# A change to a kernel

A Trainium2 kernel in raw Bass. Each change is traced through the code before it is run; then its result is given, and at the end why.

## The inputs

From the reference program:

~~~python
D_MODEL = 1024
BATCH = 1
SEQ = 512
DEPTH = 2
N_EVEN = (DEPTH + 1) // 2
N_ODD = DEPTH // 2
EPS = 1e-6
NEG_INF = -1e30
Q_BLOCK = 128
FOX_WIDTH = D_MODEL // 2
FOX_HEAD_DIM = 64
FOX_HEADS = FOX_WIDTH // FOX_HEAD_DIM
SC_WIDTH = D_MODEL - FOX_WIDTH
SC_GROUPS = SC_WIDTH // 64
SC_K = 3
AB_IN = 3 * FOX_WIDTH + FOX_HEADS + 3 * SC_WIDTH
LRU_WIDTH = D_MODEL
LRU_BW = 256
LRU_BLOCKS = LRU_WIDTH // LRU_BW
RG_CONV_K = 4
RG_C = 8.0
RG_MIN_RAD = 0.9
RG_MAX_RAD = 0.999
MEM_LEN = 256
MEM_HEADS = 4
MEM_HEAD_DIM = D_MODEL // MEM_HEADS
D_FF = ((8 * D_MODEL // 3 + 255) // 256) * 256
D_MIX = D_MODEL
POOL_WIDTH = D_MIX // 4
POOL_WINDOWS = (2, 4, 8, 16)
POOL_GROUP_DIM = POOL_WIDTH // len(POOL_WINDOWS)
NSA_WIDTH = D_MIX - POOL_WIDTH
N_Q_HEADS = 8
HEAD_DIM = NSA_WIDTH // N_Q_HEADS
N_KV_GROUPS = 2
HEADS_PER_GROUP = N_Q_HEADS // N_KV_GROUPS
KV_WIDTH = N_KV_GROUPS * HEAD_DIM
N_BRANCHES = 3
CMP_STRIDE = 16
CMP_BLOCK = 2 * CMP_STRIDE
SLC_BLOCK = 64
WINDOW = 512
def setup_inputs(seed=0):
    out = dict(first_inputs(seed))
    for name, value in second_inputs(seed + 1).items():
        if name != "x":
            out[name + "_2"] = value
    return out
def setup_inputs(seed=0):
    import zlib
    import numpy as np
    out = dict(_drawn_inputs(seed))
    spreads = {}
    factors = {'g_mix_post': 2.668,
     'g_cross_pre': 3.039,
     'g_cross_post': 2.722,
     'g_ffn_pre': 2.776,
     'g_ffn_post': 3.911,
     'c_conv_b': 3.164,
     'c_b_a': 39.359,
     'c_b_i': 8.0,
     'pool_scale_2': 22.623,
     'cmp_pos_k_2': 90.331,
     'cmp_k_w1_2': 2.841,
     'cmp_k_w2_2': 2.874,
     'cmp_pos_v_2': 33.072,
     'ln1_b_2': 3.445,
     'b_gate_2': 2.855}
    for name, (base, spread) in spreads.items():
        noise = np.random.default_rng([zlib.crc32(name.encode()), seed]).standard_normal(out[name].shape)
        drawn = base * np.exp(spread * noise) if base else spread * noise
        out[name] = jnp.asarray(drawn.astype(out[name].dtype))
    for name, factor in factors.items():
        out[name] = (out[name] * factor).astype(out[name].dtype)
    return out
~~~

## The kernel

This version passes the check below. Parts that the changes do not touch are left out, as marked.

~~~python
from contextlib import ExitStack
import numpy as np
import concourse.bass as bass
from concourse import mybir
F32 = mybir.dt.float32
F32R = mybir.dt.float32r
BF16 = mybir.dt.bfloat16
ALU = mybir.AluOpType
ACT = mybir.ActivationFunctionType
AX = mybir.AxisListType
S = 512
D = 1024
# ... lines 13 to 26 left out
def shape_constants():
    p = np.arange(128)
    ident = np.eye(128, dtype=np.float32)
# ... lines 30 to 38 left out
    return np.ascontiguousarray(np.concatenate([ident, causal, cmul, cadd, fac], axis=1))
# ... lines 40 to 54 left out
    def __init__(self, sem, by=1):
        self.sem, self.by, self.n, self.points, self.known = sem, by, 0, {}, False
    def up(self, *point):
        self.n += self.by
        self.name(*point)
        return self.by
# ... lines 61 to 65 left out
    def at(self, *point):
        return self.sem, self.points[point] if self.known else self.by
# ... lines 68 to 73 left out
        self.e, self.met = e, {}
    def wait_ge(self, sem, value):
        if self.met.get(sem.name, 0) < value:
            self.met[sem.name] = value
            self.e.wait_ge(sem, value)
# ... lines 79 to 157 left out
def build(nc, T, out):
    with ExitStack() as ctx:
        def sb(name, shape, dt=F32):
            return ctx.enter_context(nc.sbuf_tensor(name, shape, dt))
        def counter(name, by=1):
            return Count(ctx.enter_context(nc.semaphore(name)), by)
        X = sb("X", [128, NT, D])
        HT = sb("HT", [128, 2, NK, S], F32R)
        STG = sb("STG", [128, NSTG, USZ])
        WR = sb("WR", [128, NWR, 2, USZ], F32R)
        BC = sb("BC", [128, 2, D])
        RB = sb("RB", [128, 4096], F32R)
        BIG = sb("BIG", [128, 11264])
        XN = sb("XN", [128, 2, D])
        CST = sb("CST", [128, 536])
        VC = sb("VC", [128, 96])
        CL = sb("CL", [128, 8])
        EPSC = sb("EPSC", [128, 4])
        STAT = sb("STAT", [128, 96])
        PW = sb("PW", [128, 2, 2, 128])
        W2 = sb("W2", [96, 4, 96])
        POS = sb("POS", [96, 4, 32])
        BG = sb("BG", [128, 2, 24])
        GT = sb("GT", [128, NT, 24])
        BF = sb("BF", [8, 1])
        MB = sb("MB", [128, 256], BF16)
        FX = sb("FX", [96, 320])
        CUM = sb("CUM", [8, 512])
        P = ctx.enter_context(nc.psum_tensor("P", [128, 8, 512], F32))
        IDENT = CST[:, 0:128]
        IDB, CAUSB = MB[:, 0:128], MB[:, 128:256]
        CMUL = CST[:, 256:380].rearrange("p (t n) -> p t n", t=NT)
        CADD = CST[:, 380:504].rearrange("p (t n) -> p t n", t=NT)
        FAC = CST[:, 504:536].rearrange("p (i n) -> p i n", i=2)
        mm, ac, ve = counter("matmul_done"), counter("scalar_done"), counter("vector_done")
        pw_zero = counter("pool_weight_zeroed")
# ... lines 194 to 202 stand in the diff
        H4 = lambda z, k: HT[:, z, k, :]
        tbank = lambda s, t, half: 4 + 2 * (t % 2) + half if s in ("fox", "lru") else 2 * t + half
        ybank = lambda t: P[:, 2 * t:2 * t + 2, :]
        tcol = lambda t: slice(t * 128, (t + 1) * 128)
        PB = [BC[:, i // 2, 512 * (i % 2):512 * (i % 2) + 512] for i in range(NP)]
        PTB = [XN[:, i // 2, 512 * (i % 2):512 * (i % 2) + 512] for i in range(NP)]
        RB4 = RB[:, :].rearrange("p (s k n) -> p s k n", s=2, k=4)
        MT = RB[:, :].rearrange("p (s k n) -> p s k n", s=2, k=NK)
        ACTS = BIG[:, :].rearrange("p (f n) -> p f n", f=22)
        F_QA = BIG[:, 0:4096].rearrange("p (h n) -> p h n", h=8)
        F_KA = BIG[:, 4096:8192].rearrange("p (h n) -> p h n", h=8)
        F_V = BIG[:, 8192:10240].rearrange("p (t n) -> p t n", t=NT)
        F_ON = BIG[:, 10240:11264].rearrange("p (a n) -> p a n", a=2)
        F_YB = [F_ON[:, 0, :], F_ON[:, 1, :], PTB[2], PTB[3]]
        F_CW = VC[:, 16:28].rearrange("p (j i) -> p j i", j=3)
        F_C = [BIG[:, 4096 + 2048 * i:4096 + 2048 * i + 512] for i in range(2)]
        F_CU = [BIG[:, 4096 + 2048 * i + 512:4096 + 2048 * i + 1026] for i in range(2)]
        F_AC = [BIG[:, 4096 + 2048 * i + 1028:4096 + 2048 * i + 1540] for i in range(2)]
        X_Q = BIG[:, 0:4096].rearrange("p (k n) -> p k n", k=NK)
        X_K = BIG[:, 4096:6144].rearrange("p (k n) -> p k n", k=NK)
        X_V = BIG[:, 6144:8192].rearrange("p (t n) -> p t n", t=2)
        X_ON = BIG[:, 8192:10240].rearrange("p (a n) -> p a n", a=2)
        L_Y = BIG[:, 0:4096].rearrange("p (k n) -> p k n", k=NK)
        L_UC = BIG[:, 4096:7168].rearrange("p (q j n) -> p q j n", q=3, j=2)
        L_RG = BIG[:, 7168:9216].rearrange("p (i n) -> p i n", i=4)
        L_AG = BIG[:, 9216:11264].rearrange("p (i n) -> p i n", i=4)
        L_TM = XN[:, :, :].rearrange("p a (b n) -> p (a b) n", b=2)
        L_GE = L_TM
        L_UR = RB[:, :].rearrange("p (q s j n) -> p q s j n", q=2, s=2, j=2)
        L_CW = VC[:, 28:60].rearrange("p (j i) -> p j i", j=4)
        L_CB, L_BA, L_BI = VC[:, 60:68], VC[:, 68:76], VC[:, 76:84]
# ... lines 234 to 249 left out
        N_GT = [BC[0:62, 0, 96 * z:96 * z + 96] for z in range(2)]
# ... lines 251 to 290 left out
                         sum=[STAT[:, 16 + 16 * (t % 2) + 8 * br + h:17 + 16 * (t % 2) + 8 * br + h] for h in hs],
                         o=[P[:, N_OB(br) + h // 4, (h % 4) * 96:(h % 4) * 96 + 96] for h in hs],
                         v=[[N_V[:, br, j, (h // 4) * 96:(h // 4) * 96 + 96] for j in range(t + 1)] for h in hs])
                    for t in ORDER["n"] for br in range(2)
                    for hs in (heads_of(t, h0) for h0 in range(0, 8, len(heads_of(t, 0))))]
        items_of = {"fox": fox_items, "x0": cross_items, "x1": cross_items, "n0": nsa_items, "n1": nsa_items}
        s_banks = {"f": (2, 3, 4), "x": (2, 3), "n": (2, 3)}
        t_banks = {"f": (5, 6, 7), "x": (4, 5), "n": (4, 5)}
        last_banks = {"f": (1,), "x": (6, 7), "n": (0, 1)}
        on_parts = {"f": (0, 4, F_ON), "x": (0, 8, X_ON), "n": (2, 6, N_ON)}
        where = {}
        def att_steps(s):
            items = items_of[s]()
            n = len(items)
            later = []
            for i in range(n + 3):
                if 0 <= i - 3 < n and items[i - 3]["last"]:
                    later.append((i + (1 if s == "fox" else 2), i - 3))
                done = [j for at, j in later if at <= i or i == n + 2]
                later = [x for x in later if x[1] not in done]
                yield (i, items[i] if i < n else None, items[i - 2] if 0 <= i - 2 < n else None,
                       items[i - 3] if 0 <= i - 3 < n else None, [items[j] for j in done])
        def end_of(items, j):
            while not items[j]["last"]:
                j += 1
            return j
        def same_heads(items, i):
            return next((j for j in range(i - 1, -1, -1) if set(items[j]["heads"]) & set(items[i]["heads"])), None)
        turned_by_vector = lambda it, j: len(it["heads"]) == 4 or j % 2 == 1
        def nsa_hook(i):
            parts = {"scores": (2, 9, 23, 37), "norm": (3, 10, 24, 38), "turn": (5, 16, 32, 40), "out": (7, 20, 36, 44)}
# ... lines 322 to 335 stand in the diff
                dst = STG[0:p, n % NSTG, 0:k * w].rearrange("p (z k n) -> p z k n", z=len(srcs), k=k // len(srcs))
                for z, src in enumerate(srcs):
                    sp.dma_start(dst[:, z], src).then_inc(landed[n % NSTG].sem, landed[n % NSTG].up())
                landed[n % NSTG].name("unit", n)
            for t in range(NT):
                g.wait_ge(*ve.at("f5", "x", t))
                sp.dma_start(out[0, tcol(t), :], X[:, t, :]).then_inc(stored.sem, stored.up())
            stored.name("out")
            g.wait_ge(*stored.at("out"))
        def gpsimd(po):
            g = Gate(po)
            def gain(i, s, vec):
                src = vec.rearrange("(a n) -> a n", a=1).partition_broadcast(128)
# ... lines 349 to 355 stand in the diff
            g.wait_ge(*pw_zero.at("zero"))
            for o, i in pool_w:
                po.dma_start(o, i).then_inc(small_in.sem, small_in.up())
            small_in.name("all")
            g.wait_ge(*ve.at("positions"))
            po.memset(F_QA[64:128, :, :], 0.0).then_inc(pw_zero.sem, pw_zero.up("zeros_q"))
            g.wait_ge(*pw_zero.at("zeros_q"))
            po.memset(F_QA[64:66, :, :], 1.0).then_inc(pw_zero.sem, pw_zero.up("ones_q"))
            g.wait_ge(*ve.at("fox", "yb", 3))
            po.memset(F_KA[64:128, :, :], 0.0).then_inc(pw_zero.sem, pw_zero.up("zeros_k"))
            g.wait_ge(*pw_zero.at("zeros_k"))
            po.memset(F_KA[64:66, :, :], 1.0).then_inc(pw_zero.sem, pw_zero.up("ones_k"))
            g.wait_ge(*pw_zero.at("ones_k"))
            g.wait_ge(*ve.at("fox", "neg_cum"))
            po.dma_start(F_KA[65:66, :, :], F_QA[0:8, 4, :]).then_inc(cum_in.sem, cum_in.up("k"))
            g.wait_ge(*ve.at("start", "xn", 3))
            memory(0)
            g.wait_ge(*ve.at("fox", "cum"))
            po.dma_start(F_QA[64:65, :, :], CUM[:, :]).then_inc(cum_in.sem, cum_in.up("q"))
            for l in range(2):
                a = ("fox", "lru")[l]
                if l:
                    g.wait_ge(*ve.at("f0", "xn", 3))
                    memory(1)
                    g.wait_ge(*mm.at("mem", 1, "T", 1, 1))
                else:
                    g.wait_ge(*mm.at("fox", "t", len(fox_items()) - 1))
                gain(0, a, T["g_mix_post"][l])
                gain(1, a, T["g_cross_pre"][l])
                g.wait_ge(*mm.at(f"x{l}", "t", 15))
                gain(0, f"x{l}", T["g_cross_post"][l])
                gain(1, f"x{l}", T["g_ffn_pre"][l])
                g.wait_ge(*ve.at(f"x{l}", "x", 3))
                gain(0, f"f{l}", T["g_ffn_post"][l])
                if l == 0:
                    g.wait_ge(*ve.at("x0", "xn", 3))
                    gain(1, "f0", T["g_mix_pre"][1])
            g.wait_ge(*ve.at("x1", "xn", 3))
            for l in range(2):
                for part in range(3):
                    s = (f"f{2 + 2 * l}", f"n{l}", f"f{3 + 2 * l}")[part]
                    before = ("f1", "f2", "n0", "f3", "f4", "n1")[3 * l + part]
                    if part == 1:
                        g.wait_ge(*ve.at(before, "slot", 21))
                        po.memset(BIG[96:128, 0:6144], 0.0).then_inc(pw_zero.sem, pw_zero.up("zeros", s))
                        g.wait_ge(*mm.at(before, "group", 2))
                        po.memset(RB[96:128, 0:3968].bitcast(F32), 0.0).then_inc(pw_zero.sem, pw_zero.up("block_zeros", s))
                    g.wait_ge(*(mm.at(s, "t", len(nsa_items()) - 1) if part == 1 else ve.at(before, "x", 3)))
                    gain(0, s, T[("ln1_g_2", "ln2_g_2", "ln3_g_2")[part]][l])
                    gain(1, s, T[("ln1_b_2", "ln2_b_2", "ln3_b_2")[part]][l])
        def tensor(pe):
# ... lines 407 to 409 left out
            def room(b, *until):
                for count, point in held[b]:
                    g.wait_ge(*count.at(*point))
                held[b] = list(until)
                return b
            def pick(banks, *until):
                n = turns.get(banks, 0)
                turns[banks] = n + 1
                return room(banks[n % len(banks)], *until)
            ALL = (0, 1, 2, 3, 4, 5, 6, 7)
            def mm3(o, lh, ll, rh, rl, first, last):
                pe.matmul(o, lh, rh, start=first, stop=False)
                pe.matmul(o, lh, rl, start=False, stop=False)
                return pe.matmul(o, ll, rh, start=False, stop=last)
            def tr(o, i, n=128):
                return pe.transpose(o, i, IDENT[0:n, 0:n])
            def take(name):
                n = U[name]
                _, _, _, k, w = units[n]
                g.wait_ge(*ve.at("lo", n))
                return [WR[:, n % NWR, z, 0:k * w].rearrange("p (k n) -> p k n", k=k) for z in range(2)]
            def drop(name):
                mm.name("w", U[name])
            def feat(w, c, m, b, point, rhs=None, n=S, nk=NK):
                for k in range(nk):
                    rh, rl = rhs(k) if rhs else (H4(0, k), H4(1, k))
                    last = mm3(P[0:m, b, 0:n], w[0][:, k, c:c + m], w[1][:, k, c:c + m], rh, rl, k == 0, k == nk - 1)
                last.then_inc(mm.sem, mm.up(*point))
            def turn(s, t):
                g.wait_ge(*ve.at(s, "xn" if s in rms and rms[s][1] else "x", t))
                src = turn_src(s, t)
                for half in range(2):
                    b = room(tbank(s, t, half), (ve, (s, "lo", t, half)))
                    for j in range(4):
                        k = 4 * half + j
                        last = tr(P[:, b, j * 128:(j + 1) * 128], src[:, k * 128:(k + 1) * 128])
# ... lines 446 to 452 stand in the diff
                    halves, turn_at = 3, {0: (2,), 2: (3,)}
                turns[ALL] = 4
                for part in ([(i, 0, 256) for i in range(halves)], [(i, 256, 512) for i in range(halves)] +
                             [(i, 0, 512) for i in range(halves, 4)]):
                    for i, lo, hi in part:
                        name, c, point, reader = blocks[i]
                        if hi == 256:
                            for t in turn_at.get(i, ()):
                                turn(prev, t)
                            g.wait_ge(*ve.at(prev, "lo", 1, 1))
                        else:
                            if i == 0:
                                for t in turn_at.get(halves, ()):
                                    turn(prev, t)
                            g.wait_ge(*ve.at(prev, "lo", 3, 1))
                        w = take(name)
                        b = room(i, reader) if lo == 0 else i
                        for k in range(NK):
                            last = mm3(P[:, b, lo:hi], w[0][:, k, c:c + 128], w[1][:, k, c:c + 128],
                                       HT[:, 0, k, lo:hi], HT[:, 1, k, lo:hi], k == 0, k == NK - 1)
                        last.then_inc(mm.sem, mm.up(*(point if hi == 512 else ("half", *point))))
                        where[point] = i
                        if hi == 512 and (i == 3 or blocks[i + 1][0] != name):
                            drop(name)
            def out_groups(s, nk):
                rows_of = [name[2] for name in down_units(s, nk)]
                return [[k] for k in rows_of[:-2]] + [rows_of[-2:]]
            def out_tile(s, nk, operand, points, t, n, plain=False):
                groups = out_groups(s, nk)
                if n == 0:
                    free = (ve, (s, "yfree", t)) if s in rms else (ac, (s, "sq", t))
                    room(2 * t, free)
                    room(2 * t + 1, free)
# ... lines 486 to 513 left out
            def attend(s, need, values, hook=None):
                sbank, tbank = s_banks[s[0]], t_banks[s[0]]
                items = items_of[s]()
                def turn_result(t, banks=None):
                    k0, nk, on = on_parts[s[0]]
                    g.wait_ge(*ve.at(s, "on", "x", t))
                    for j0 in range(0, nk, 4):
                        m = min(4, nk - j0)
                        b = room(banks[j0 // 4], (ve, (s, "olo", t, j0))) if banks else pick(tbank, (ve, (s, "olo", t, j0)))
# ... lines 523 to 526 left out
                for i, a, b_, c_, ends in att_steps(s):
# ... lines 528 to 545 left out
                        b = pick(tbank, (ve if turned_by_vector(b_, j0) else ac, (s, "tc", j0)))
                        where[s, "t", j0] = b
                        g.wait_ge(*ac.at(s, "e", j0))
                        for j in range(len(b_["heads"]) * b_["kext"] // 128):
                            last = tr(P[:, b, j * 128:(j + 1) * 128], PB[j0 % NP][:, j * 128:(j + 1) * 128])
                        last.then_inc(mm.sem, mm.up(s, "t", j0))
                    if c_:
                        j0 = i - 3
                        if c_["first"]:
                            for b in c_["obanks"]:
                                room(b, (ve, (s, "on", end_of(items, j0))))
                        g.wait_ge(*values)
                        g.wait_ge(*(ve if turned_by_vector(c_, j0) else ac).at(s, "tc", j0))
                        nj = c_["kext"] // 128
                        for n, o in enumerate(c_["o"]):
                            for j in range(nj):
                                c = (n * nj + j) * 128
                                last = pe.matmul(o, PTB[j0 % NP][:, c:c + 128], c_["v"][n][j], start=j == 0, stop=j == nj - 1)
                        last.then_inc(mm.sem, mm.up(s, "o", j0))
                    for it in ends:
                        if i < len(items) + 2 and not (s[0] == "n" and not it["br"]):
                            turn_result(it["t"])
                return lambda: turn_result(items[-1]["t"], last_banks[s[0]])
            def memory_turn(l):
                for t in range(2):
                    g.wait_ge(*ve.at("mem", l, t))
                    for half in range(2):
                        b = pick(ALL, (ve, ("mem", l, "lo", t, half)))
                        where["mem", l, t, half] = b
                        for j in range(4):
                            k = 4 * half + j
# ... lines 577 to 583 stand in the diff
                first_feats([(("fox", "b", 0), 0, ("fox", "b", 0), (ve, ("fox", "yb", 0))),
                             (("fox", "b", 1), 0, ("fox", "b", 1), (ve, ("fox", "yb", 1))),
                             (("fox", "c", 0), 0, ("fox", "c", 0), (ac, ("fox", "c", 0))),
                             (("fox", "c", 0), 128, ("fox", "c", 1), (ac, ("fox", "c", 1)))], "start")
                g.wait_ge(*small_in.at("all"))
                b = where["vectors"] = pick(ALL, (ve, ("vectors",)))
                tr(P[:, b, 0:96], BIG[0:96, 0:128], 96).then_inc(mm.sem, mm.up("vectors"))
                b = where["positions"] = pick(ALL, (ve, ("positions",)))
                for i in range(4):
                    last = tr(P[0:96, b, i * 32:(i + 1) * 32], BIG[0:32, 128 + 96 * i:224 + 96 * i], 32)
                last.then_inc(mm.sem, mm.up("positions"))
                for c in range(2):
                    if c:
                        wb, wc = take(("fox", "b", 2)), take(("fox", "c", 1))
                        for j in range(2):
                            i = 2 + j
                            b = where["fox", "b", i] = pick(ALL, (ve, ("fox", "yb", i)))
                            feat(wb, 128 * j, 128, b, ("fox", "b", i))
                            b = where["fox", "c", i] = pick(ALL, (ac, ("fox", "c", i)))
                            feat(wc, 128 * j, 128, b, ("fox", "c", i))
                        drop(("fox", "b", 2))
                        drop(("fox", "c", 1))
                    wu = take(("fox", "u", c))
                    for j in range(2):
                        i = 2 * c + j
                        b = where["fox", "u", i] = pick(ALL, (ve, ("fox", "cu", i)))
                        feat(wu, 128 * j, 128, b, ("fox", "u", i))
                    drop(("fox", "u", c))
                wf = take(("fox", "f"))
                b = where["fox", "f"] = pick(ALL, (ve, ("fox", "z")))
                feat(wf, 0, 128, b, ("fox", "f"))
# ... lines 615 to 634 left out
                g.wait_ge(*cum_in.at("q"))
# ... lines 636 to 638 left out
            def cross(l):
                s, prev = f"x{l}", ("fox", "lru")[l]
                turns[ALL] = 0
                g.wait_ge(*ve.at("mem", l, "lo", 1, 1))
# ... lines 643 to 650 left out
                for t in range(4):
                    room(t, (ve, (s, "v", t)))
# ... lines 653 to 663 left out
                g.wait_ge(*ve.at(prev, "lo", 3, 1))
# ... lines 665 to 712 left out
            def nsa(l, prev):
# ... lines 714 to 724 left out
                def compress(z):
                    b = where[s, "cmp", z] = pick(ALL, (ac, (s, "gh", z)))
                    g.wait_ge(*pw_zero.at("block_zeros", s))
# ... lines 728 to 804 left out
                def cmp_out(t):
                    room(0, (ve, (s, "co", t)))
                    room(1, (ve, (s, "co", t)))
# ... lines 808 to 824 left out
                g.wait_ge(*pw_zero.at("zeros", s))
# ... lines 826 to 866 left out
        def scalar(a):
            g = Gate(a)
            def hi(n, part=0, of=1):
                _, _, p, k, w = units[n]
                g.wait_ge(*landed[n % NSTG].at("unit", n))
                if n >= NWR:
                    g.wait_ge(*mm.at("w", n - NWR))
                cut = slice(part * k * w // of, (part + 1) * k * w // of)
                a.copy(WR[0:p, n % NWR, 0, cut], STG[0:p, n % NSTG, cut]).then_inc(
                    ac.sem, ac.up("hi", n, *((part,) if part < of - 1 else ())))
            def after(name, part=0, of=1):
                if U[name] + 3 < len(units):
                    hi(U[name] + 3, part, of)
# ... lines 880 to 892 left out
            def turn(s, t):
                for half in range(2):
# ... lines 895 to 897 left out
                    a.copy(HT[:, 0, ks, tcol(t)], ps).then_inc(ac.sem, ac.up(s, "hi", t, half))
            def norm_tile(s, t, between=None, turned=None, middle=None):
                if s in rms:
# ... lines 901 to 915 left out
                    if pre:
                        if post:
                            g.wait_ge(*ve.at(s, "x", t))
                        else:
                            g.wait_ge(*x_in[t].at("x"))
# ... lines 921 to 974 left out
                            continue
                        t, (k0, nk, _) = it["t"], on_parts[s[0]]
                        for j0 in range(0, nk, 4):
                            m = min(4, nk - j0)
                            g.wait_ge(*mm.at(s, "O", t, j0))
                            ps = P[:, where[s, "O", t, j0], 0:m * 128].rearrange("p (j n) -> p j n", j=m)
                            a.copy(HT[:, 0, k0 + j0:k0 + j0 + m, tcol(t)], ps).then_inc(ac.sem, ac.up(s, "ohi", t, j0))
                    split_part(s, i)
                    if tail:
                        tail(i)
            def memory_stats(l, junk):
                for t in range(2):
                    g.wait_ge(*mem_in.at(l))
                    s1, s2 = STAT[:, 88 + t:89 + t], STAT[:, 90 + t:91 + t]
                    fn(junk, BC[:, t, :], ACT.Square, accum_out=s1)
                    g.wait_ge(*ac.now())
                    fn(s2, s1, ACT.Ln, scale=1.0 / D, bias=EPSC[:, 0:1])
                    g.wait_ge(*ac.now())
                    fn(s1, s2, ACT.Exp, "mem", l, t, scale=-0.5)
            def memory_turn(l):
                for t in range(2):
                    for half in range(2):
                        g.wait_ge(*mm.at("mem", l, "T", t, half))
                        for j in range(4):
                            k = 4 * half + j
                            fn(MT[:, 0, k, tcol(t)], P[:, where["mem", l, t, half], j * 128:(j + 1) * 128], ACT.Copy,
                               "mem", l, "hi", t, k, scale=VC[:, 8 * l + k:8 * l + k + 1])
            def start():
                g.wait_ge(*ve.at("eps"))
                a.preload_act_table_set("natural_log_exp_and_others")
# ... lines 1005 to 1012 stand in the diff
            def fox():
                turn("start", 2)
                turn("start", 3)
                hi(2)
                after(("fox", "b", 0))
                after(("fox", "b", 1))
                t8 = STAT[:, 0:8]
                g.wait_ge(*ve.at("lam", "min"))
                fn(t8, t8, ACT.Exp)
                g.wait_ge(*ac.now())
                fn(t8, t8, ACT.Ln, "lam", bias=1.0)
                g.wait_ge(*small_in.at("all"))
                for c in range(2):
                    for j in range(2):
                        i = 2 * c + j
                        g.wait_ge(*mm.at("fox", "c", i))
                        if c:
                            g.wait_ge(*ve.at("fox", "yb", j))
                        a.copy(F_C[j], P[:, where["fox", "c", i], :]).then_inc(ac.sem, ac.up("fox", "c", i))
                    if c:
                        after(("fox", "b", 2))
                    after(("fox", "c", c))
                    for j in range(2):
                        i = 2 * c + j
                        g.wait_ge(*ve.at("fox", "cu", i))
                        fn(F_AC[j], F_CU[j][:, 2:514], ACT.Copy, "fox", "ac", i, scale=F_CW[:, 2, i:i + 1])
                    after(("fox", "u", c))
                after(("fox", "f"))
                e8, l8 = F_QA[0:8, 1, :], F_QA[0:8, 2, :]
                g.wait_ge(*ve.at("fox", "e"))
# ... lines 1043 to 1049 left out
                for c in range(4):
                    for i in (c, 4 + c):
# ... lines 1052 to 1054 left out
                        if i < 4:
                            g.wait_ge(*ve.at("fox", "cum"))
                            g.wait_ge(*cum_in.at("k"))
# ... lines 1058 to 1312 left out
        def vector(v):
            g = Gate(v)
            def lo(n, part=0, of=1):
                _, _, p, k, w = units[n]
                g.wait_ge(*ac.at("hi", n, *((part,) if part < of - 1 else ())))
                cut = slice(part * k * w // of, (part + 1) * k * w // of)
                v.tensor_tensor(WR[0:p, n % NWR, 1, cut], STG[0:p, n % NSTG, cut], WR[0:p, n % NWR, 0, cut].bitcast(F32),
                                ALU.subtract).then_inc(ve.sem, ve.up("lo", n, *((part,) if part < of - 1 else ())))
            def after(name, part=0, of=1):
                if U[name] + 3 < len(units):
                    lo(U[name] + 3, part, of)
            def split_part(s, i):
                if i in SPLITS[s[0]]:
                    name, part = SPLITS[s[0]][i]
                    after((s, *name), part, 4)
            def tt(o, x, y, op, *point):
                v.tensor_tensor(o, x, y, op).then_inc(ve.sem, ve.up(*point))
            def ts(o, x, s1, s2, op0, op1, *point):
                if op1 is None:
                    v.tensor_scalar(o, x, s1, None, op0).then_inc(ve.sem, ve.up(*point))
                else:
                    v.tensor_scalar(o, x, s1, s2, op0, op1).then_inc(ve.sem, ve.up(*point))
            def stt(o, x, s, y, op0, op1, *point):
                v.scalar_tensor_tensor(out=o, in0=x, scalar=s, in1=y, op0=op0, op1=op1).then_inc(ve.sem, ve.up(*point))
            def cp(o, i, *point):
                v.tensor_copy(o, i).then_inc(ve.sem, ve.up(*point))
            def fill(o, value, *point):
                v.memset(o, value).then_inc(ve.sem, ve.up(*point))
            def rest(lo_, src, hi_, *point):
                tt(lo_, src, hi_.bitcast(F32), ALU.subtract, *point)
            def turn(s, t):
                for half in range(2):
                    ks = slice(4 * half, 4 * half + 4)
                    ps = P[:, tbank(s, t, half), :].rearrange("p (j n) -> p j n", j=4)
                    g.wait_ge(*ac.at(s, "hi", t, half))
# ... lines 1348 to 1354 stand in the diff
                    post, pre, n = rms[s]
                    if post:
                        xn = norm_buf[t % n]
                        xv = xn.rearrange("p (a n) -> p a n", a=2)
                        gv = BC[:, 0, :].rearrange("p (a n) -> p a n", a=2)
                        if between and s in ("fox", "lru"):
                            between()
                        g.wait_ge(*ac.at(s, "r", t))
                        g.wait_ge(*bc[0].at(s))
                        stt(xv, ybank(t), STAT[:, t:t + 1], gv, ALU.mult, ALU.mult, s, "yfree", t)
                        g.wait_ge(*ve.now())
                        tt(X[:, t, :], X[:, t, :], xn, ALU.add, s, "x", t)
                        if turned is not None:
                            turn(s, turned)
                        if between and s not in ("fox", "lru"):
                            between()
                    if middle:
                        middle()
                    if pre:
                        scaled(s, t)
                    return
                col = lambda i: STAT[:, 4 * i + t:4 * i + t + 1]
                z = XN[:, t % 2, :]
                g.wait_ge(*mm.at(s, "y", t))
                if t >= 2:
                    g.wait_ge(*ac.at(s, "sq", t - 2))
                    g.wait_ge(*ve.at(s, "xg", t - 2))
                v.scalar_tensor_tensor(
                    out=z.rearrange("p (a n) -> p a n", a=2), in0=X[:, t, :].rearrange("p (a n) -> p a n", a=2), scalar=ALPHA,
                    in1=ybank(t), op0=ALU.mult, op1=ALU.add, accum_out=col(0)).then_inc(ve.sem, ve.up(s, "yfree", t))
                g.wait_ge(*ve.now())
                ts(col(1), col(0), -1.0 / D, None, ALU.mult, None, s, "mu", t)
                g.wait_ge(*ve.now())
                g.wait_ge(*bc[0].at(s))
                stt(X[:, t, :], z, col(1), BC[:, 0, :], ALU.add, ALU.mult, s, "xg", t)
# ... lines 1390 to 1395 left out
                g.wait_ge(*bc[1].at(s))
                stt(X[:, t, :], X[:, t, :], col(2), BC[:, 1, :], ALU.mult, ALU.add, s, "x", t)
# ... lines 1398 to 1408 left out
            def attend(s, finish, hook=None, tail=None):
                items = items_of[s]()
                for i, it, b_, c_, ends in att_steps(s):
# ... lines 1412 to 1421 left out
                    if b_ and turned_by_vector(b_, i - 2):
# ... lines 1423 to 1425 left out
                        if j >= NP:
                            g.wait_ge(*mm.at(s, "o", j - NP))
                        if s == "fox" and j == 3:
                            g.wait_ge(*ve.at("fox", "ybs", 3))
                        cp(PTB[j % NP][:, 0:kx], P[:, where[s, "t", j], 0:kx], s, "tc", j)
                    if c_ and c_["last"]:
                        finish(c_, i - 3)
                    for it in ends:
                        if s[0] == "n" and not it["br"]:
                            continue
                        t, (k0, nk, _) = it["t"], on_parts[s[0]]
                        for j0 in range(0, nk, 4):
                            m = min(4, nk - j0)
                            ps = P[:, where[s, "O", t, j0], 0:m * 128].rearrange("p (j n) -> p j n", j=m)
                            ks = slice(k0 + j0, k0 + j0 + m)
                            g.wait_ge(*ac.at(s, "ohi", t, j0))
                            rest(HT[:, 1, ks, tcol(t)], ps, HT[:, 0, ks, tcol(t)], s, "olo", t, j0)
                    split_part(s, i)
                    if tail:
                        tail(i)
            def memory_stats(l):
                for t in range(2):
                    g.wait_ge(*ac.at("mem", l, t))
                    ts(BC[:, t, :], BC[:, t, :], STAT[:, 88 + t:89 + t], None, ALU.mult, None, "mem", l, t)
            def memory_turn(l):
                for t in range(2):
                    for half in range(2):
                        for j in range(4):
                            k = 4 * half + j
                            hi_, lo_ = MT[:, 0, k, tcol(t)], MT[:, 1, k, tcol(t)]
                            g.wait_ge(*ac.at("mem", l, "hi", t, 4 * half + 3))
# ... lines 1457 to 1475 stand in the diff
                cp(POS[:, :, :], P[0:96, where["positions"], 0:128].rearrange("p (i n) -> p i n", i=4), "positions")
                lam = VC[:, 84:92]
                t8, u8 = STAT[:, 0:8], STAT[:, 8:16]
                g.wait_ge(*ve.at("vectors"))
                stt(t8, lam, -1.0, lam, ALU.mult, ALU.min, "lam", "min")
                ts(u8, lam, -1.0, 0.0, ALU.mult, ALU.max)
                g.wait_ge(*ac.at("lam"))
                g.wait_ge(*ve.now())
                tt(t8, t8, u8, ALU.add)
                g.wait_ge(*ve.now())
                ts(CL[:, :], t8, -8.0, None, ALU.mult, None, "cl")
                g.wait_ge(*small_in.at("all"))
            def fox():
                turn("start", 2)
                turn("start", 3)
                lo(2)
                after(("fox", "b", 0))
                after(("fox", "b", 1))
                vectors()
                for j in range(2):
                    fill(F_CU[j][:, 0:2], 0.0, "fox", "zero", j)
                for c in range(2):
                    if c:
                        after(("fox", "b", 2))
                    after(("fox", "c", c))
                    for j in range(2):
                        i = 2 * c + j
                        g.wait_ge(*ac.at("fox", "c", i))
                        g.wait_ge(*mm.at("fox", "u", i))
                        tt(F_CU[j][:, 2:514], F_C[j], P[:, where["fox", "u", i], :], ALU.mult, "fox", "cu", i)
# ... lines 1506 to 1522 left out
                fill(o8, 1.0)
# ... lines 1524 to 1527 left out
                cp(CUM[:, :], c8, "fox", "cum")
                memory_stats(0)
                for t in range(NT):
                    g.wait_ge(*mm.at("fox", "v", 4))
                    cp(F_V[:, t, :], P[:, where["fox", "v", t], :], "fox", "v", t)
# ... lines 1533 to 1535 left out
                for c in range(4):
                    for i in (c, 4 + c):
# ... lines 1538 to 1540 left out
                        if i < 4:
                            g.wait_ge(*ve.at("fox", "cum"))
                            g.wait_ge(*cum_in.at("k"))
                            ts(dst, ps, 0.125, None, ALU.mult, None, "fox", "qk", i)
                        else:
                            cp(dst, ps, "fox", "qk", i)
# ... lines 1547 to 1553 left out
                def finish(it, j):
# ... lines 1555 to 1562 left out
                    tt(F_ON[:, t % 2, :].rearrange("p (h d) -> p h d", h=8), P[:, t % 2, :].rearrange("p (h d) -> p h d", h=8),
                       rs.unsqueeze(2).broadcast_to([128, 8, 64]), ALU.mult, "fox", "on", j)
# ... lines 1565 to 1567 left out
            def cross(l):
# ... lines 1569 to 1574 left out
                for t in range(2):
                    for half in range(2):
                        g.wait_ge(*mm.at(s, "v", 6))
                        cp(X_V[:, t, 512 * half:512 * half + 512], P[:, 2 * t + half, :], s, "v", 2 * t + half)
                for c in range(3):
                    after((s, "q", c))
                def finish(it, j):
# ... lines 1582 to 1590 left out
                    tt(X_ON[:, t % 2, :].rearrange("p (b h d) -> p b h d", b=2, h=2),
                       P[:, b0:b0 + 2, :].rearrange("p b (h d) -> p b h d", h=2),
                       rs.rearrange("p (b h) -> p b h", b=2).unsqueeze(3).broadcast_to([128, 2, 2, 256]), ALU.mult, s, "on", j)
# ... lines 1594 to 1706 left out
            def nsa(l, prev):
# ... lines 1708 to 1711 left out
                def blocks(z):
# ... lines 1713 to 1717 left out
                    for gg in range(2):
                        src = N_KC[:, z, gg, :].rearrange("p (n y) -> p y n", y=16)
                        for x in range(2):
                            tt(bv[:, x, :, gg, :], src[:, :, x:x + 31],
                               pos[:, x, :].unsqueeze(2).broadcast_to([96, 16, 31]), ALU.add)
# ... lines 1723 to 1725 left out
                def hidden(z):
# ... lines 1727 to 1729 left out
                    cp(N_GH, P[0:96, where[s, "ght", z], 0:62], s, "gh", z)
                def second(z):
                    b = where[s, "second", z]
                    g.wait_ge(*mm.at(s, "second", z))
                    if z == 0:
                        cp(N_KCMP, P[0:96, b, 0:62], s, "second", 0)
                    else:
                        cp(N_VCMP, P[0:31, b, 0:192].rearrange("p (g n) -> p g n", g=2), s, "second", 1)
                def key(i):
# ... lines 1739 to 1741 left out
                    cp(N_KHEAD(i), P[0:96, b, :])
                    cp(N_KHEAD(3)[j:j + 32, :], P[96:128, b, :], s, "k", i)
# ... lines 1744 to 1754 left out
                fill(N_U[:, :, 0:16], 0.0)
# ... lines 1756 to 1788 left out
                for t in range(NT):
# ... lines 1790 to 1792 left out
                    cp(N_V[:, :, t, :], P[:, b, 0:384].rearrange("p (z n) -> p z n", z=2), s, "v", t)
# ... lines 1794 to 1799 left out
                wv = lambda w8: w8.rearrange("p (b h) -> p b h", b=2).unsqueeze(3).broadcast_to([128, 2, 4, 96])
                ov4 = lambda ap: ap.rearrange("p (b h d) -> p b h d", b=2, h=4)
                m8 = STAT[:, 0:8]
                def scores(t):
# ... lines 1804 to 1810 left out
                    tt(N_S8, P[:, where[s, "cs", t], 0:248].rearrange("p (h n) -> p h n", h=8),
                       CADD[:, t, :].unsqueeze(1).broadcast_to([128, 8, 31]), ALU.add, s, "s8", t)
# ... lines 1813 to 1815 left out
                    tt(N_S8, N_S8, m8.unsqueeze(2).broadcast_to([128, 8, 31]), ALU.subtract, s, "s8m", t)
                def cmp_norm(t):
                    g.wait_ge(*ac.at(s, "e8", t))
                    tt(N_S8, N_S8, CMUL[:, t, :].unsqueeze(1).broadcast_to([128, 8, 31]), ALU.mult, s, "p8", t)
# ... lines 1820 to 1876 left out
        for count in counts:
# ... lines 1878 to 1894 left out
_INS = ["x", "mem", "g_mix_pre", "g_mix_post", "g_cross_pre", "g_mem", "g_cross_post", "g_ffn_pre", "g_ffn_post",
# ... lines 1896 to 1900 left out
def kernel(**inputs):
# ... lines 1902 to 1904 left out
    arrays, T = {}, {}
    for name in _INS:
        a = np.ascontiguousarray(inputs[name][..., packed_columns()] if name == "w_in_2" else inputs[name])
        arrays[f"in_{name}_dram"] = a
        T[name] = nc.dram_tensor(f"in_{name}_dram", a.shape, mybir.dt.from_np(a.dtype), kind="ExternalInput").ap()
    c = shape_constants()
    arrays["in_consts_dram"] = c
    T["consts"] = nc.dram_tensor("in_consts_dram", c.shape, mybir.dt.from_np(c.dtype), kind="ExternalInput").ap()
# ... lines 1913 to 1916 left out
~~~

## The check

Each version is built for the chip and then run in the instruction-level simulator with its race detector on. The run must end, and the outputs must be finite and agree with the reference within bounds. A version can fail by a data race, a semaphore race, a deadlock, NaN or inf, wrong values, a read of memory that it has not written, or a refusal by the build. The simulator fills memory that was never written with NaN and refuses most reads of bytes that still belong to an earlier tile. The race detector takes semaphore waits and drains, with what follows from them, as order. Queue order serves between TensorE's matmuls and transposes, except in the row-tile case below; on another engine it does not order a compute instruction's write after an earlier compute instruction's read, whatever the distance. It also counts as data races, when nothing orders them, two engines on one PSUM bank and 32-partition quadrant, reads included; two matmuls from different row tiles of one tiling mode into one bank and quadrant; and two Pool instructions in which different Q7 cores both read or both write the same 16 partitions, the cores being counted from each operand's start partition. A wait on an engine's compute instruction covers its earlier compute instructions. Most reads of SBUF or PSUM bytes last written under another tensor's name are refused, padding included.

## Change 1, to the kernel above

~~~diff
--- before.py
+++ after.py
@@ -194,9 +194,10 @@
         landed = [counter(f"weight_landed{i}", 16) for i in range(NSTG)]
         bc = [counter(f"gain_landed{i}", 16) for i in range(2)]
         x_in = [counter(f"x_landed{t}", 16) for t in range(NT)]
+        row_in = counter("first_gain_landed", 16)
         consts_in, small_in, mem_in = counter("consts_landed", 16), counter("small_landed", 16), counter("mem_landed", 16)
         cum_in, stored = counter("cum_landed", 16), counter("out_stored", 16)
-        counts = [mm, ac, ve, pw_zero, *landed, *bc, *x_in, consts_in, small_in, mem_in, cum_in, stored]
+        counts = [mm, ac, ve, pw_zero, *landed, *bc, *x_in, row_in, consts_in, small_in, mem_in, cum_in, stored]
         units = weight_units(T)
         U = {u[0]: n for n, u in enumerate(units)}
         nsplit = [0, 0]
@@ -322,14 +323,16 @@
             return [(part, ORDER["n"][at.index(i)]) for part, at in parts.items() if i in at]
         def sync(sp):
             g = Gate(sp)
-            sp.dma_start(CST[:, :], T["consts"]).then_inc(consts_in.sem, consts_in.up("consts"))
             def tiles(*ts):
                 for t in ts:
                     sp.dma_start(X[:, t, :], T["x"][0, tcol(t), :]).then_inc(x_in[t].sem, x_in[t].up("x"))
-            tiles(0, 1)
+            tiles(0)
+            sp.dma_start(IDENT, T["consts"][:, 0:128]).then_inc(consts_in.sem, consts_in.up("ident"))
+            tiles(1)
             for n, (_, srcs, p, k, w) in enumerate(units):
                 if n == 2:
                     tiles(2, 3)
+                    sp.dma_start(CST[:, 128:536], T["consts"][:, 128:536]).then_inc(consts_in.sem, consts_in.up("consts"))
                 if n >= NSTG:
                     g.wait_ge(*ac.at("hi", n - NSTG))
                     g.wait_ge(*ve.at("lo", n - NSTG))
@@ -349,7 +352,8 @@
                 po.dma_start(BC[:, i:i + 1, :], src).then_inc(bc[i].sem, bc[i].up(s))
             def memory(l):
                 po.dma_start(BC[:, :, :], T["mem"][0].rearrange("(t p) n -> p t n", p=128)).then_inc(mem_in.sem, mem_in.up(l))
-            gain(1, "start", T["g_mix_pre"][0])
+            po.dma_start(BC[0:1, 0:1, :], T["g_mix_pre"][0].rearrange("(a n) -> a n", a=1).unsqueeze(0)).then_inc(
+                row_in.sem, row_in.up("row"))
             po.memset(PW[:, :, :, :], 0.0).then_inc(pw_zero.sem, pw_zero.up("zero"))
             for o, i in small:
                 po.dma_start(o, i).then_inc(small_in.sem, small_in.up())
@@ -446,7 +450,7 @@
                     last.then_inc(mm.sem, mm.up(s, "T", t, half))
             def first_feats(blocks, prev):
                 if prev == "start":
-                    halves, turn_at = 2, {1: (2,), 2: (3,)}
+                    halves, turn_at = 2, {1: (2, 3)}
                 elif prev in rms and rms[prev][1]:
                     halves, turn_at = 4, {2: (2,), 3: (3,)}
                 else:
@@ -577,7 +581,13 @@
                             last = tr(P[:, b, j * 128:(j + 1) * 128], BC[:, t, k * 128:(k + 1) * 128])
                         last.then_inc(mm.sem, mm.up("mem", l, "T", t, half))
             def start():
-                g.wait_ge(*consts_in.at("consts"))
+                g.wait_ge(*row_in.at("row"))
+                g.wait_ge(*ve.at("ones"))
+                for half in range(2):
+                    b = room(6 + half, (ve, ("gain",)))
+                    last = pe.matmul(P[:, b, :], CUM[0:1, 0:128], BC[0:1, 0, 512 * half:512 * half + 512], start=True, stop=True)
+                last.then_inc(mm.sem, mm.up("gain"))
+                g.wait_ge(*consts_in.at("ident"))
                 turn("start", 0)
                 turn("start", 1)
             def fox():
@@ -1005,8 +1015,8 @@
                 norm_tile("start", 0)
                 norm_tile("start", 1)
                 turn("start", 0)
+                hi(0)
                 turn("start", 1)
-                hi(0)
                 hi(1)
                 norm_tile("start", 2)
                 norm_tile("start", 3)
@@ -1348,7 +1358,7 @@
                     rest(HT[:, 1, ks, tcol(t)], ps, HT[:, 0, ks, tcol(t)], s, "lo", t, half)
             def scaled(s, t):
                 g.wait_ge(*ac.at(s, "rp", t))
-                g.wait_ge(*bc[1].at(s))
+                g.wait_ge(*(ve.at("gain") if s == "start" else bc[1].at(s)))
                 stt(norm_buf[t % rms[s][2]], X[:, t, :], STAT[:, 8 + t:9 + t], BC[:, 1, :], ALU.mult, ALU.mult, s, "xn", t)
             def norm_tile(s, t, between=None, turned=None, middle=None):
                 if s in rms:
@@ -1457,19 +1467,22 @@
                             stt(lo_, P[:, where["mem", l, t, half], j * 128:(j + 1) * 128], VC[:, 8 * l + k:8 * l + k + 1],
                                 hi_.bitcast(F32), ALU.mult, ALU.subtract, *(("mem", l, "lo", t, half) if j == 3 else ()))
             def start():
-                g.wait_ge(*consts_in.at("consts"))
                 fill(EPSC[:, 0:1], RMS_EPS)
                 fill(EPSC[:, 1:2], LN_EPS, "eps")
-                cp(MB[:, :], CST[:, 0:256], "masks")
+                fill(CUM[0:1, 0:128], 1.0, "ones")
+                g.wait_ge(*mm.at("gain"))
+                cp(BC[:, 1, :].rearrange("p (a n) -> p a n", a=2), P[:, 6:8, :], "gain")
                 norm_tile("start", 0)
                 norm_tile("start", 1)
                 turn("start", 0)
+                lo(0)
                 turn("start", 1)
-                lo(0)
                 lo(1)
                 norm_tile("start", 2)
                 norm_tile("start", 3)
             def vectors():
+                g.wait_ge(*consts_in.at("consts"))
+                cp(MB[:, :], CST[:, 0:256], "masks")
                 g.wait_ge(*mm.at("vectors"))
                 cp(VC[:, :], P[:, where["vectors"], 0:96], "vectors")
                 g.wait_ge(*mm.at("positions"))
~~~

### Trace

**Step 1. The hunks, in order.**
- Semaphores: `row_in` is new, by 16, and joins `counts`.
- `sync`: the single CST DMA becomes two. `IDENT` (columns 0:128, point "ident") goes between x tiles 0 and 1. Columns 128:536 (point "consts") go after tiles 2 and 3, at n == 2. Both increment `consts_in`.
- `gpsimd`: the broadcast gain into BC[:,1] becomes a one-row DMA into BC[0:1,0:1,:], on `row_in`.
- `first_feats`, "start": `turn_at` goes from {1:(2,), 2:(3,)} to {1:(2,3)}.
- `tensor.start`: two K=1 matmuls go into banks 6 and 7, then the wait on "ident".
- `scalar.start`: `hi(0)` moves before `turn("start", 1)`.
- `scaled`: "start" waits on `ve.at("gain")`.
- `vector.start`: it fills CUM[0:1,0:128] and copies P[:,6:8,:] to BC[:,1,:]; `lo(0)` moves up. The wait on "consts" and the MB copy move to `vectors()`.

**Step 2. Row DMA shapes.** The source vector of 1024 becomes [1,1024], then [1,1,1024] by `unsqueeze(0)`. The destination BC[0:1,0:1,:] is [1,1,1024]. Both are F32, so no cast arises, and the shapes agree.

**Step 3. The gain matmuls.** lhsT is CUM[0:1,0:128], K=1 and M=128. rhs is BC[0:1,0,512h:512h+512], N=512. Each output is 128×512 fp32, exactly one bank, with start=True and stop=True. Both operands start at partition 0 and are F32 in SBUF. Each product is 1.0 × gain with one term, so the values hold. CUM row 0 is written by `fill(..., "ones")` and awaited through `ve.at("ones")`. The BC row is awaited through `row_in` at 16, a semaphore with one increment.

**Step 4. Reading the gain back.** Vector waits `mm.at("gain")`, which sits on the second matmul. Matmuls complete in program order, so both banks are finished. `cp(BC[:,1,:]..., P[:,6:8,:])` matches [128,2,512] on both sides. The reader `scaled` waits `ve.at("gain")`.

**Step 5. Can banks 6 and 7 be overwritten before the copy?** For "start", `tbank` gives 2t+half: t=0 takes 0,1; t=1 takes 2,3; t=2 takes 4,5; t=3 takes 6,7. `room(6 + half, (ve, ("gain",)))` leaves the copy in `held`, and turn 3 calls `room` on the same banks, which waits for it. This is closed. The scratch output of scalar's norm statistics stands in omitted lines 901 to 915, so its place is unknown and no finding is taken from it.

**Step 6. Later writers of BC and CUM.** `memory(0)` overwrites BC after `ve.at("start","xn",3)`. That follows the vector copy, which waited for the matmuls, so the reads of both BC rows are covered. The later `cp(CUM[:, :], c8, ...)` is on Vector after the same matmul wait. Both are safe.

**Step 7. `first_feats` by hand, halves=2.** Trip (0,0,256) waits lo 1 and takes unit 0. Trip (1,0,256) calls turn 2 and turn 3, then takes unit 1. Trip (0,256,512) looks up `turn_at.get(2, ())`, which is now empty, waits lo 3, and works. Can turn 3 hang here? It needs xn 3 from Vector, which follows `lo(1)`. That needs `hi(1)` and the landing of unit 1, not the block-1 matmuls. Tiles 2 and 3 are issued at n == 2. The printed lines show no cycle.

**Step 8. `hi(0)` and `lo(0)` earlier.** `hi(0)` waits only for landed unit 0, since n < NWR. `lo(0)` waits for `hi(0)`. Both engines move the same item, and the points follow emission order. There is no circular wait.

**Step 9. Masks later.** `vectors()` waits `consts_in.at("consts")`, now 32, the full total, before reading CST[:,0:256]. The point "masks" still exists, and its consumers belong to the attention after `vectors()`. Vector, waiting at 32, is sound.

**Step 10. Tensor's wait on "ident".** `consts_in.up("ident")` gives 16 and `consts_in.up("consts")` gives 32. `g.wait_ge(*consts_in.at("ident"))` is therefore `consts_in >= 16`. Can the second DMA's increments help meet it? The sync queue issues x0, ident, x1, unit 0, unit 1, x2, x3, then CST[:,128:536]. The only waits in between are those under `if n >= NSTG`. `NSTG` is in an omitted line, but for n = 0 and 1 the branch would name unit n-NSTG, so a ring of more than one slot means no wait. Nothing printed makes sync wait for ident's completion.

The Trainium skill's DMA page (Bandwidth & Descriptors) says that up to 16 engines each add their own +1, that completion is not FIFO per issuing engine, and that two in-flight DMAs sharing a semaphore can pass the earlier threshold too soon. Part of the count may come from the second DMA while some IDENT partitions are still missing.

**Step 11. Does another order protect it?** Tensor's preceding waits are `row_in`, from the Pool queue, and `ve.at("ones")`, and neither concerns ident. Turn 0 waits on xn 0, which depends on x0 and the gain. None of these excludes the second DMA being in flight. The transposes then read IDENT on the strength of this 16.

**Step 12. A comparison for calibration.** `x_in` has one semaphore per tile and `landed` one per slot, which keeps such increments apart. `cum_in` uses "k" then "q" on one semaphore, with a wait at 16. Whether omitted lines order k before q is not visible, so it neither clears nor condemns step 10.

**Step 13. Weighing.** The matmul broadcast, bank reuse, turn schedule and masks all close. One fault remains: the wait at 16 on `consts_in`, which two unordered DMAs on the sync queue can meet. It comes at the start of the kernel, before the first transpose. The forecast is a semaphore race there, with doubt because `cum_in` may show the same form being accepted.

Verdict before the run: it fails with a semaphore race (chance of passing: 36 in 100).

### Result

The version failed with a semaphore race.

~~~text
SemaphoreRace: PE (I-57) waits for semaphore $114 consts_landed >= 16, which can be met by SP (I-23838) (incremented it to 16) and also by SP (I-23844) (incremented it to 32): on hardware the wait may pass after either.
~~~

## Trying a fix

Step 10 found this fault. PE (I-57) is `consts_in.at("ident")` at 16; SP I-23838 is the IDENT DMA, and I-23844, which reaches 32, carries columns 128:536. IDENT needs its own semaphore, and the "masks" copy, which reads both pieces, must wait on both.

~~~diff
--- before.py
+++ after.py
@@ -196,7 +196,8 @@
         x_in = [counter(f"x_landed{t}", 16) for t in range(NT)]
         row_in = counter("first_gain_landed", 16)
+        ident_in = counter("ident_landed", 16)
         consts_in, small_in, mem_in = counter("consts_landed", 16), counter("small_landed", 16), counter("mem_landed", 16)
         cum_in, stored = counter("cum_landed", 16), counter("out_stored", 16)
-        counts = [mm, ac, ve, pw_zero, *landed, *bc, *x_in, row_in, consts_in, small_in, mem_in, cum_in, stored]
+        counts = [mm, ac, ve, pw_zero, *landed, *bc, *x_in, row_in, ident_in, consts_in, small_in, mem_in, cum_in, stored]
         units = weight_units(T)
         U = {u[0]: n for n, u in enumerate(units)}
@@ -328,5 +329,5 @@
                     sp.dma_start(X[:, t, :], T["x"][0, tcol(t), :]).then_inc(x_in[t].sem, x_in[t].up("x"))
             tiles(0)
-            sp.dma_start(IDENT, T["consts"][:, 0:128]).then_inc(consts_in.sem, consts_in.up("ident"))
+            sp.dma_start(IDENT, T["consts"][:, 0:128]).then_inc(ident_in.sem, ident_in.up("ident"))
             tiles(1)
             for n, (_, srcs, p, k, w) in enumerate(units):
@@ -588,5 +589,5 @@
                     last = pe.matmul(P[:, b, :], CUM[0:1, 0:128], BC[0:1, 0, 512 * half:512 * half + 512], start=True, stop=True)
                 last.then_inc(mm.sem, mm.up("gain"))
-                g.wait_ge(*consts_in.at("ident"))
+                g.wait_ge(*ident_in.at("ident"))
                 turn("start", 0)
                 turn("start", 1)
@@ -1483,4 +1484,5 @@
             def vectors():
                 g.wait_ge(*consts_in.at("consts"))
+                g.wait_ge(*ident_in.at("ident"))
                 cp(MB[:, :], CST[:, 0:256], "masks")
                 g.wait_ge(*mm.at("vectors"))
~~~

Each of the two semaphores now has one DMA, so a wait at 16 can be met only by the transfer it names. Joining `counts` gives the new counter the same treatment as the others. Vector waits for both pieces before reading columns 0:256. The remaining risk is a second fault hidden by the first: a left-out reader of the constants that relied on the early wait, or a left-out use of banks 6 and 7. A pass is likely. Chance of passing: 83 in 100.

The patched version passed the check.

The run confirms that a semaphore for each piece removes the race; the patched version was not run on a chip. The patch cures the fault and gives up no part of the change. The cause's "must wait on both" is too strong: the copy must come after both DMAs, but Vector's first-tile turns likely order it behind TensorE's identity wait already, through left-out lines.

## Why change 1 failed

An uncounted increment is safe behind a wait for at least a count if it is ordered after that wait, or after the increments which the wait counts. The second DMA was ordered after neither. Before the change one DMA filled CST, so 16 was the full total.

The Trainium skill's DMA page gives the reason: each engine posts its own +1, so with two DMAs in flight on one semaphore, fast engines can supply two each while a slow one has supplied none. On a chip the first transposes could then read missing IDENT rows, so the harm is real in principle, though several transfers lie between the two and may make it unlikely (not run).

The trace in hindsight. The forecast was right. Step 10 decided it, with 16 and 32 recounted correctly, and step 11 showed that TensorE's other waits order neither DMA. Step 5 likely names the wrong left-out lines: for "start", statistics of X have to follow the printed wait on `x_in[t]`, which puts them in lines 921 to 974; nothing in its finding on banks 6 and 7 rests on that. The placing of the "masks" consumers in step 9 and the unit numbers in step 7 rest on left-out lines. The patched version keeps the matmul broadcast, the changed turn schedule, the earlier `hi(0)` and `lo(0)` and the later mask copy, so the result of that check settles those doubts in the simulator. It also shows that the "k" and "q" increments of `cum_in`, left open in step 12, are accepted there.

To carry over. When two DMAs share one semaphore, as after a split, check every wait below the full total: unless the second DMA is issued only after the first has landed or after that wait has been met, or other waits already show the waiting engine that the first has landed, its increments can stand in for the first's.
